# A change to a kernel

A Trainium2 kernel in Tile. Each change is traced through the code before it is run; then its result is given, and at the end why.

## The reference

~~~python
import math
import jax, jax.numpy as jnp
from jax import lax
import numpy as np
D_MODEL = 1024
BATCH = 1
SEQ = 1024
DEPTH = 1
CHUNK = 64
Q_BLOCK = 128
POOL_WINDOWS = (2, 4, 8, 16)
N_POOL_GROUPS = len(POOL_WINDOWS)
POOL_GROUP_DIM = D_MODEL // 8
POOL_DIM = N_POOL_GROUPS * POOL_GROUP_DIM
N_HEADS = 8
HEAD_DIM = D_MODEL // 16
V_HEAD_DIM = 2 * HEAD_DIM
QK_DIM = N_HEADS * 2 * HEAD_DIM
V_DIM = N_HEADS * V_HEAD_DIM
IN_DIM = POOL_DIM + 2 * QK_DIM + V_DIM
D_FF = 4 * D_MODEL
N_BRANCHES = 2
EPS = 1e-6
kernel_name = "hybrid_pool_diffattn_gated_encoder"
def rmsnorm(x, g):
    xf = x.astype(jnp.float32)
    y = xf * lax.rsqrt(jnp.mean(xf * xf, axis=-1, keepdims=True) + EPS)
    return (y * g.astype(jnp.float32)).astype(x.dtype)
def head_rmsnorm(x, g):
    xf = x.astype(jnp.float32)
    return xf * lax.rsqrt(jnp.mean(xf * xf, axis=-1, keepdims=True) + EPS) * g.astype(jnp.float32)
def alibi_slopes(n):
    return jnp.asarray(np.array([2.0 ** (-8.0 * (i + 1) / n) for i in range(n)], dtype=np.float32))
def pool_mixer(u, w_grp, scale):
    B, S, _ = u.shape
    uf = u.astype(jnp.float32).reshape(B, S, N_POOL_GROUPS, POOL_GROUP_DIM)
    csum = jnp.pad(jnp.cumsum(uf, axis=1), ((0, 0), (1, 0), (0, 0), (0, 0)))
    t = jnp.arange(S)
    pooled = []
    for g, w in enumerate(POOL_WINDOWS):
        lo = jnp.maximum(t + 1 - w, 0)
        win_sum = csum[:, 1:, g] - csum[:, lo, g]
        cnt = (t + 1 - lo).astype(jnp.float32)
        pooled.append(win_sum / cnt[None, :, None])
    mixed = jnp.stack(pooled, axis=2) - uf
    y = jnp.einsum('bsgc,gcd->bsgd', mixed, w_grp.astype(jnp.float32))
    return (y.reshape(B, S, POOL_DIM) * scale.astype(jnp.float32)).astype(u.dtype)
def diff_attention(q, k, v, g_q, g_k, lam, g_sub, lambda_init):
    B, S = q.shape[0], q.shape[1]
    qn = head_rmsnorm(q, g_q) * (HEAD_DIM ** -0.5)
    kn = head_rmsnorm(k, g_k)
    vf = v.astype(jnp.float32)
    lam = lam.astype(jnp.float32)
    slopes = alibi_slopes(N_HEADS)
    pos = jnp.arange(S)
    key_chunk = pos // CHUNK
    nb = S // Q_BLOCK
    q_blocks = qn.reshape(B, nb, Q_BLOCK, N_HEADS, 2, HEAD_DIM).transpose(1, 0, 2, 3, 4, 5)
    q_pos = pos.reshape(nb, Q_BLOCK)
    neg = jnp.finfo(jnp.float32).min
    def block(args):
        qblk, qp = args
        s = jnp.einsum('bqhid,bkhid->bihqk', qblk, kn)
        dist = jnp.abs(qp[:, None] - pos[None, :]).astype(jnp.float32)
        bias = -slopes[:, None, None] * dist
        allowed = key_chunk[None, :] <= (qp // CHUNK)[:, None]
        s = jnp.where(allowed, s + bias, neg)
        p = jax.nn.softmax(s, axis=-1)
        a = p[:, 0] - lam * p[:, 1]
        return jnp.einsum('bhqk,bkhe->bqhe', a, vf)
    o = lax.map(block, (q_blocks, q_pos))
    o = o.transpose(1, 0, 2, 3, 4).reshape(B, S, N_HEADS, V_HEAD_DIM)
    o = head_rmsnorm(o, g_sub) * (1.0 - lambda_init)
    return o.reshape(B, S, V_DIM).astype(v.dtype)
def setup_inputs(seed: int = 0) -> dict:
    key = jax.random.key(seed)
    ks = jax.random.split(key, 20)
    f32 = jnp.float32
    def nrm(k, shape, fan_in):
        return jax.random.normal(k, shape, f32) * (fan_in ** -0.5)
    def gain(k, shape):
        return 1.0 + 0.05 * jax.random.normal(k, shape, f32)
    return {
        "x": jax.random.normal(ks[0], (BATCH, SEQ, D_MODEL), f32),
        "g_mix": gain(ks[1], (DEPTH, D_MODEL)),
        "w_in": nrm(ks[2], (DEPTH, D_MODEL, IN_DIM), D_MODEL),
        "w_pool_grp": nrm(ks[3], (DEPTH, N_POOL_GROUPS, POOL_GROUP_DIM, POOL_GROUP_DIM), POOL_GROUP_DIM),
        "pool_scale": gain(ks[4], (DEPTH, POOL_DIM)),
        "g_q": gain(ks[5], (DEPTH, HEAD_DIM)),
        "g_k": gain(ks[6], (DEPTH, HEAD_DIM)),
        "lambda_qk": 0.1 * jax.random.normal(ks[7], (DEPTH, 4, HEAD_DIM), f32),
        "g_sub": gain(ks[8], (DEPTH, V_HEAD_DIM)),
        "w_branch_pool": nrm(ks[9], (DEPTH, POOL_DIM, D_MODEL), POOL_DIM),
        "w_branch_attn": nrm(ks[10], (DEPTH, V_DIM, D_MODEL), V_DIM),
        "w_gate": nrm(ks[11], (DEPTH, D_MODEL, N_BRANCHES * D_MODEL), D_MODEL),
        "b_gate": 0.01 * jax.random.normal(ks[12], (DEPTH, N_BRANCHES * D_MODEL), f32),
        "w_out": nrm(ks[13], (DEPTH, D_MODEL, D_MODEL), D_MODEL),
        "g_ffn": gain(ks[14], (DEPTH, D_MODEL)),
        "w_up": nrm(ks[15], (DEPTH, D_MODEL, D_FF), D_MODEL),
        "w_down": nrm(ks[16], (DEPTH, D_FF, D_MODEL), D_FF),
    }
def reference(x, g_mix, w_in, w_pool_grp, pool_scale, g_q, g_k, lambda_qk, g_sub,
              w_branch_pool, w_branch_attn, w_gate, b_gate, w_out, g_ffn, w_up, w_down):
    B, S, _ = x.shape
    for l in range(DEPTH):
        lambda_init = 0.8 - 0.6 * math.exp(-0.3 * l)
        h = rmsnorm(x, g_mix[l])
        z = h @ w_in[l]
        u_pool = z[..., :POOL_DIM]
        q = z[..., POOL_DIM:POOL_DIM + QK_DIM].reshape(B, S, N_HEADS, 2, HEAD_DIM)
        k = z[..., POOL_DIM + QK_DIM:POOL_DIM + 2 * QK_DIM].reshape(B, S, N_HEADS, 2, HEAD_DIM)
        v = z[..., POOL_DIM + 2 * QK_DIM:].reshape(B, S, N_HEADS, V_HEAD_DIM)
        y_pool = pool_mixer(u_pool, w_pool_grp[l], pool_scale[l])
        lq = lambda_qk[l].astype(jnp.float32)
        lam = jnp.exp(jnp.sum(lq[0] * lq[1])) - jnp.exp(jnp.sum(lq[2] * lq[3])) + lambda_init
        y_attn = diff_attention(q, k, v, g_q[l], g_k[l], lam, g_sub[l], lambda_init)
        gates = jax.nn.sigmoid(h @ w_gate[l] + b_gate[l])
        merged = (gates[..., :D_MODEL] * (y_pool @ w_branch_pool[l])
                  + gates[..., D_MODEL:] * (y_attn @ w_branch_attn[l]))
        x = x + merged @ w_out[l]
        h2 = rmsnorm(x, g_ffn[l])
        x = x + jnp.square(jax.nn.relu(h2 @ w_up[l])) @ w_down[l]
    return x
_drawn_inputs = setup_inputs
def setup_inputs(seed=0):
    import zlib
    import numpy as np
    out = dict(_drawn_inputs(seed))
    spreads = {}
    factors = {'pool_scale': 2.671, 'g_q': 2.828, 'g_k': 2.782, 'g_sub': 2.739, 'b_gate': 8.0}
    for name, (base, spread) in spreads.items():
        noise = np.random.default_rng([zlib.crc32(name.encode()), seed]).standard_normal(out[name].shape)
        drawn = base * np.exp(spread * noise) if base else spread * noise
        out[name] = __import__('jax').numpy.asarray(drawn.astype(out[name].dtype))
    for name, factor in factors.items():
        out[name] = (out[name] * factor).astype(out[name].dtype)
    return out
~~~

## The kernel

This version passes the check below. Parts that the changes do not touch are left out, as marked.

~~~python
from contextlib import ExitStack, contextmanager, nullcontext
import concourse.bass as bass
import concourse.tile as tile
from concourse import mybir
from concourse.masks import make_identity
from concourse._compat import with_exitstack
F32 = mybir.dt.float32
F32R = mybir.dt.float32r
I32 = mybir.dt.int32
AF = mybir.ActivationFunctionType
ALU = mybir.AluOpType
AX = mybir.AxisListType
PSUM = bass.MemoryType.PSUM
DRAM = bass.MemoryType.DRAM
P = 128
S = 1024
D = 1024
NT = S // P
NK = D // P
H = 8
HD = 64
POOLD = 512
WINDOWS = (2, 4, 8, 16)
EPS = 1e-6
# ... lines 25 to 29 left out
N_Q, N_QN = 2, 3
# ... lines 31 to 36 left out
N_W1, N_W2 = 9, 16
POOL_W = (3,)
# ... lines 39 to 47 stand in the diff
}
O_TAIL = "a0 70 n0 71 n1 72 n2 40 s0 n3 73 41 s1 42 t0 s2 43 t1 s3"
# ... lines 50 to 73 left out
):
    nc = tc.nc
    x, out = x[0], out[0]
    w_in, w_gate, w_out = w_in[0], w_gate[0], w_out[0]
    w_branch_pool, w_branch_attn = w_branch_pool[0], w_branch_attn[0]
    w_up, w_down, w_pool_grp = w_up[0], w_down[0], w_pool_grp[0]
    const = ctx.enter_context(tc.tile_pool(name="const", bufs=1))
    dram = ctx.enter_context(tc.tile_pool(name="dram", bufs=1, space=DRAM))
# ... lines 82 to 90 left out
    fq = attn.enter_context(tc.tile_pool(name="fq", bufs=1))
# ... lines 92 to 94 left out
    def pad(pool_, n):
        pool_.tile([P, n], F32, tag=f"pad{n}", name=f"pad{n}")
# ... lines 97 to 102 left out
    def ut(shape, dt, name):
        return up.tile(shape, dt, tag="U", name=name)
    def raw(shape, name):
        return rpool.tile(shape, F32, tag="raw", name=name)
    def f(ap):
        return ap.bitcast(F32)
    def split(hi, lo, src, lo_eng=None):
        made = nc.scalar.copy(hi, src)
        (lo_eng or nc.vector).tensor_tensor(lo, src, f(hi), op=ALU.subtract)
        return made
    def mm3(ps, lhs_hi, lhs_lo, rhs_hi, rhs_lo, first, last, more=False):
# ... lines 114 to 118 left out
    def wt(shape, name, dt=F32R):
# ... lines 120 to 123 left out
    def w_tile(shape, name, i, dt=F32R):
        return wpool.tile(shape, dt, tag=f"W{int(i)}", name=name, bufs=N_W // 2)
    def fw_tile(shape, name, dt=F32R):
        return fwpool.tile(shape, dt, tag="fw", name=name)
# ... lines 128 to 130 left out
        return fp.tile(shape, F32, tag="fr", name=name, bufs=N_FR)
    def fu_tile(name):
        return fq.tile([P, S], F32, tag="fu", name=name)
    loads = {}
    def load_rows(src, r0, c0, name, tile_fn):
        rw = raw([P, 2, 512], f"r{name}")
        loads[name[:2]] = nc.sync.dma_start(rw, src[r0 : r0 + 2 * P, c0 : c0 + 512].rearrange("(kk p) c -> p kk c", p=P))
        ws = []
        for j in range(2):
            w = tile_fn([P, 2, 512], f"w{name}_{j}")
            split(w[:, 0], w[:, 1], rw[:, j, :], nc.gpsimd)
            ws.append(w)
        return ws
    def load_split(src, r0, name, tile_fn):
        rw = raw([P, S], f"r{name}")
        nc.sync.dma_start(rw, src[r0 : r0 + P, :])
        ts = []
        for th in range(2):
            t = tile_fn([P, 2, 512], F32R, f"{name}_{th}", th)
            split(t[:, 0, :], t[:, 1, :], rw[:, th * 512 : (th + 1) * 512])
            ts.append(t)
        return ts
    def gate(gts, c):
        for gt, c0, c1 in gts:
# ... lines 155 to 161 left out
    identf = const.tile([P, P], F32, name="identf")
# ... lines 163 to 165 left out
    mhalf = const.tile([P, NT], F32, name="mhalf")
# ... lines 167 to 171 left out
    gs = const.tile([P, 1], F32, name="gs")
    zero = const.tile([P, 1], F32, name="zero")
    g_cols = const.tile([P, NK], F32, name="g_cols")
    y_dram = dram.tile([D, S], F32, name="y_dram")
    r_dram = dram.tile([H, S], F32, name="r_dram")
# ... lines 177 to 183 stand in the diff
    def norm_transpose(xt, gb, t, dst, hn, small, banks):
        th, c0 = t // 4, (t % 4) * P
        ss = small.tile([P, 1], F32, tag="ss", name=f"ss{t}", bufs=2)
        rs = small.tile([P, 1], F32, tag="rs", name=f"rs{t}", bufs=2)
        nc.scalar.activation(hn, xt, AF.Square, accum_out=ss)
        rsq(rs, ss, 1, 1.0 / D)
        for j in range(2):
            js = slice(j * 512, (j + 1) * 512)
# ... lines 192 to 230 left out
    def fill_proj(ws, th, name, bank_fn=fill_bank):
# ... lines 232 to 247 left out
        for th in range(2):
# ... lines 249 to 269 left out
            m = fq.tile([P, 2, 512], F32R, tag="mx", name=f"mix{g}_{th}")
# ... lines 271 to 280 left out
        for th in range(2):
# ... lines 282 to 289 left out
        for gen in [gate_cols(c) for c in (2 * NK - 2, 2 * NK - 1)] * 2:
            next(gen)
            yield
    def fillers():
        gate_units = gates()
        for _ in range(G_FIRST):
            next(gate_units)
            yield
        for g in range(4):
            for _ in pool_group(g):
                yield
                next(gate_units)
# ... lines 302 to 307 stand in the diff
        ps_o = ph.enter_context(tc.tile_pool(name="ps_o", bufs=1, space=PSUM))
        ps_t = ph.enter_context(tc.tile_pool(name="ps_t", bufs=N_T, space=PSUM))
        def s1(shape, dt, name, tag, bufs=1):
            return sp.tile(shape, dt, tag=tag, name=name, bufs=bufs)
# ... lines 312 to 315 left out
        def behind():
            with ExitStack() as stack:
                for ins in queued.values():
                    stack.enter_context(tc.issue_after(ins))
                yield
        def q(make, *args, **kw):
            if not in_turn[0]:
                return make(*args, **kw)
            with behind():
                done = make(*args, **kw)
            queued[done.ins.engine] = done.ins
            return done
# ... lines 328 to 334 stand in the diff
            xs[t] = htile([P, D], F32, f"x{t}", 1) if t < 2 else ut([P, D], F32, f"x{t}")
            for c in range(0, D, 512 if t < 2 else D):
                e = c + 512 if t < 2 else D
                loads[f"x{t}"] = q(nc.sync.dma_start, xs[t][:, c:e], x[t * P : (t + 1) * P, c:e])
# ... lines 339 to 341 left out
        def load_w(h, kp, raw_fn=raw):
            rw = raw_fn([P, 2, 384], f"rqkv{h}_{kp}")
# ... lines 344 to 363 left out
        KV = {}
# ... lines 365 to 383 left out
        gqk = sp.tile([P, 2, HD], F32, name="gqk")
        q(nc.sync.dma_start, gqk[:, 0, :], g_q[0].partition_broadcast(P))
# ... lines 386 to 392 stand in the diff
        row = {}
        def squares(t):
            hn = hn_tile(t)
            ss, s1_, rs = (sp.tile([P, 1], F32, name=f"{n}{t}") for n in ("ssa", "ssb", "rsa"))
# ... lines 397 to 400 left out
        def scale(t):
# ... lines 402 to 438 left out
        def split_k(k, hi=True):
# ... lines 440 to 476 left out
        split_h(0, 3, h0[1])
# ... lines 478 to 484 stand in the diff
        split_h(1, 2, h1[1])
# ... lines 486 to 502 left out
        def distances():
            di = ut([P, S], I32, "di")
            nc.gpsimd.iota(di, pattern=[[-1, S]], base=S - P, channel_multiplier=1)
            nc.scalar.activation(dist, di, AF.Abs)
            nc.gpsimd.memset(dist[0:64, S - 64 : S], MASKED)
        def columns():
# ... lines 509 to 514 stand in the diff
            nc.vector.tensor_reduce(ls, lp, axis=AX.X, op=ALU.add)
            nc.scalar.activation(ls, ls, AF.Exp)
            nc.vector.scalar_tensor_tensor(
                nlam, ls[:, 1:2], -LAMBDA_INIT, ls[:, 0:1], op0=ALU.add, op1=ALU.subtract
            )
        lp = sp.tile([P, 2, HD], F32, name="lp")
        ls = sp.tile([P, 2], F32, name="ls")
        nlam = sp.tile([P, 1], F32, name="nlam")
        st = {}
# ... lines 524 to 537 stand in the diff
            st[h, t] = {"z": z}
            for k in range(NK):
                l_hi = hT[k // 2, th, 0][:, k % 2, c0 : c0 + P]
                l_lo = hT[k // 2, th, 1][:, k % 2, c0 : c0 + P]
                w = Wh[h][k]
                mm3(z[:, 0:384], l_hi, l_lo, w[:, 0, :], w[:, 1, :], k == 0, k == NK - 1)
# ... lines 544 to 556 stand in the diff
                qn,
                z[:, 0:256].rearrange("p (a b) -> p a b", a=4),
# ... lines 559 to 572 stand in the diff
                qn = st[h, t + j]["qn"]
# ... lines 574 to 577 left out
            Q = sp.tile([P, 2, 2, 2 * P], F32R, tag="Q", name=f"Q{h}_{t}", bufs=N_Q)
            halves = (slice(0, HD), slice(HD, P))
            c1 = c0 + 2 * P
# ... lines 581 to 589 stand in the diff
                nc.scalar.copy(Q[other, m, 1, :], q)
            for j in range(2):
                st[h, t + j]["Q"] = Q[:, :, :, j * P : (j + 1) * P]
            yield
        def stage_scores(h, t):
            K, Q = KV[h][0], st[h, t]["Q"]
# ... lines 596 to 599 left out
            else:
                s = [ut([P, S], F32, f"s{h}_{t}_{i}") for i in range(2)]
            nm = sp.tile([P, 2, 2], F32, tag="nm", name=f"nm{h}_{t}", bufs=3)
            Z = Zs[h]
# ... lines 604 to 629 stand in the diff
                    yield
# ... lines 631 to 637 stand in the diff
                nc.vector.tensor_scalar(zero, Z[:, 1, t : t + 1], 0.0, None, op0=ALU.mult)
            st[h, t]["a"] = s[0]
            yield
        def new_AT(h, p):
            views, groups = {}, []
            for j in range(0, 2 * p + 2, 4):
                if 2 * p + 2 - j >= 4:
                    hi = ut([P, 4, 256], F32R, f"AT{h}_{p}_{j}h")
                    lo = ut([P, 4, 256], F32R, f"AT{h}_{p}_{j}l")
                else:
                    b = ut([P, 2, 2, 256], F32R, f"AT{h}_{p}_{j}")
                    hi, lo = b[:, 0], b[:, 1]
# ... lines 650 to 727 left out
        def stage(w, g):
# ... lines 729 to 745 left out
            elif w == "R" and t == NT - 1:
                yield from stage_norm(h)
            elif w == "W" and t == 0 and h:
# ... lines 749 to 777 stand in the diff
                if LX[t] == g:
                    load_x(t)
            for t in range(1, NT):
# ... lines 781 to 783 left out
            if g == G_DIST:
                with behind():
# ... lines 786 to 793 stand in the diff
                    i = g - tok[1]
                    gens[tok] = stage(tok[0], i) if 0 <= i < N else iter(())
                next(gens[tok], None)
            for gen in gens.values():
                for _ in gen:
                    pass
            while made < F_UNITS and made < (g - F_FROM) * F_PACE:
                next(units)
# ... lines 802 to 812 stand in the diff
    def vt(shape, dt, name):
        return vpool.tile(shape, dt, tag="V", name=name)
# ... lines 815 to 820 left out
    def ypt_tile(shape, dt, name, th):
        return htile(shape, dt, name, 0)
    def tmp(name):
        nbank[1] += 1
        return fr_tile([P, 512], name) if nbank[1] % 4 in (1, 2) else fo_tile(name)[:, 0:512]
    nbank.append(0)
# ... lines 827 to 834 stand in the diff
    def load_bp(d):
        rw = raw([P, 4, 2 * P], f"rbp{d}")
# ... lines 837 to 843 left out
    def half(d, th):
        return mp[d][:, th * 512 : (th + 1) * 512]
    def gated_pool(d):
# ... lines 847 to 849 left out
        w = ws_bp.pop(d)
        for th in range(2):
            ps = bank(f"bp{d}_{th}")
# ... lines 853 to 898 stand in the diff
            mm3(
                ps, wa[j][d][:, 0, c], wa[j][d][:, 1, c], *pair(by_[j][d]),
# ... lines 901 to 905 left out
    def merge(d, th, k, eng):
        ga = tmp(f"ga{d}_{th}")
        gate([(ga, th * 512, (th + 1) * 512)], NK + d)
        out_ = ga if k.space == PSUM else k
        nc.vector.tensor_tensor(out_, k, ga, op=ALU.mult)
        add(eng, half(d, th), half(d, th), out_)
# ... lines 912 to 936 stand in the diff
        b_product(X[i], "1", i)
        nc.scalar.copy(x1[i], X[i])
# ... lines 939 to 967 left out
    for i in range(4):
# ... lines 969 to 980 stand in the diff
        kw = {} if space is None else {"space": space}
        return stack.enter_context(
            tc.tile_pool(name=name, bufs=bufs, reuse_waits="tile", side=side, **kw)
# ... lines 984 to 989 left out
    pr2 = [pool_of(hs, "pr20", 1, side="right")]
    nt = pool_of(norms, "nt", 1, side="right")
    py = [pool_of(norms, f"py{i}", 1, side="right") for i in range(4)]
# ... lines 993 to 999 left out
    W_SRC = {
# ... lines 1001 to 1004 left out
        src, d0, dh = W_SRC[j]
        room = fw_tile if j in "67" else lambda shape, name: w_tile(shape, name, j not in "23")
# ... lines 1007 to 1011 left out
        c0 = t * P
# ... lines 1013 to 1022 left out
    def b_split(q, c0, src, eng):
        hi, lo = Bq[q]
        return split(hi[:, :, c0 : c0 + P], lo[:, :, c0 : c0 + P], src, eng)
# ... lines 1026 to 1029 left out
        nc.scalar.activation(sq, src, AF.Square, accum_out=squares[t][:, j : j + 1])
# ... lines 1031 to 1050 left out
    nd = dram.tile([4, P, 4, P], F32, name="nd")
    def first_half(t):
        b11, b21 = norm_turn(t, lambda j, name: o_bank(name, 2 * (t % 2) + j))
# ... lines 1054 to 1059 left out
    kept_b, turned = {}, {}
# ... lines 1061 to 1073 left out
    X = [o_bank(f"oX{t}", t) for t in range(4)]
# ... lines 1075 to 1116 left out
    for step in O_TAIL.split():
# ... lines 1118 to 1145 left out
    by = pool_of(mlp_ps, "by", 1, PSUM)
    bm = pool_of(mlp_ps, "bm", 1, PSUM)
    bx = pool_of(mlp_ps, "bx", 1, PSUM)
    def ev(name, shape=(P, 512)):
        return e1.tile(list(shape), F32, tag="ev", name=name)
# ... lines 1151 to 1153 left out
    def second_half(t, after=None):
        c0 = (t - 4) * P
# ... lines 1156 to 1158 left out
        t1, t2 = (ev(f"{n}_{t}", (P, 4, P)) for n in ("t1", "t2"))
        T1s[t] = t1
        cs = slice(c0, c0 + P)
        sub(dve, t1, kept_b[t][:, 0], f(Bq["11"][0][:, :, cs]))
# ... lines 1163 to 1169 stand in the diff
            if q == "T1":
                b_split(q, c0, T1s[t], dve)
            elif q == "T3":
                sub(dve, t3, b22, t3)
                b_split(q, c0, t3, dve)
# ... lines 1175 to 1183 stand in the diff
        (n, q): dram.tile([P, 2, 512], F32, name=f"ud{n}_{q}") for n in U_NAMES for q in range(NP // 2)
    }
    SIDES = {
# ... lines 1187 to 1191 left out
    def u_product(ps, j, a):
        hi, lo = Bq[SIDES[j][1]]
# ... lines 1194 to 1205 left out
    def up_pair(p):
        cols_p = w_up[:, p * 2 * P : (p + 1) * 2 * P].rearrange("(kk p) (i c) -> i p kk c", p=P, i=2)
        def load(i, pool_):
# ... lines 1209 to 1215 stand in the diff
        X = bx.tile([P, 512], F32, tag="X", name=f"X{p}", bufs=4)
        Y = (by if p % 2 else bx).tile([P, 512], F32, tag="Y", name=f"Y{p}")
        u_product(X, "1", a_op(p, "11", A["11"], dve))
# ... lines 1219 to 1227 left out
        def store(name, src, queue=nc.sync):
            queue.dma_start(ud[name, p // 2][:, p % 2, :], src)
# ... lines 1230 to 1236 stand in the diff
                [P, 4, P], F32, tag="sm", name=f"s{i}_{p}"
# ... lines 1238 to 1252 left out
        U3 = ev(f"U3_{p}")
# ... lines 1254 to 1263 left out
        s1 = ev(f"us1_{p}")
# ... lines 1265 to 1281 left out
        for _ in range(2 - p):
# ... lines 1283 to 1287 left out
    for p, q in enumerate(("T1", "T3", "22", "T4")):
        if p > 1:
            next(pairs[p])
        if q == "T3":
# ... lines 1292 to 1299 stand in the diff
    e2 = [pool_of(hs, "e20", 2, side="right")]
    pr2.append(pool_of(hs, "pr21", N_R2 - 1, side="right"))
    e2.append(pool_of(hs, "e21", N_E2 - 2, side="right"))
    now, tc.cur_priority = tc.cur_priority, body
    for _ in pairs[0]:
# ... lines 1305 to 1313 left out
        for _ in pairs[p]:
# ... lines 1315 to 1320 left out
    puo = pool_of(ctx, "puo", 8, side="right")
# ... lines 1322 to 1324 left out
    pwo = pool_of(ctx, "pwo", 8)
    pd = pool_of(ctx, "pd", 1)
    bd = pool_of(ctx, "bd", 1, PSUM)
    wd = w_down.rearrange("(q i ab p) c -> ab p q i c", i=2, ab=2, p=P)
# ... lines 1329 to 1337 left out
        r = prws[0 if first else 1].tile([P, 2, 512], F32, tag="rw", name=f"wd{j}_{q}_{ab}{dh}")
        nc.sync.dma_start(r, wd[ab, :, q, :, dh * 512 : (dh + 1) * 512])
        return r
    def second(j, q):
        if j == "1":
            b11[q] = quarter(j, q, 0, 0)
            return b11[q]
        if j == "5":
            return T1s[q]
        if j == "2":
            return quarter(j, q, 1, 0)
        if j == "3":
            return quarter(j, q, 1, 1)
        if j == "6":
            b22 = quarter(j, q, 1, 1)
            T2s[q] = kept("T2", q)
            sub(dve, T2s[q], b22, T1s[q])
            return T2s[q]
        if j == "7":
            b22, b12 = quarter(j, q, 1, 1), quarter(j, q, 0, 1)
            sub(dve, b22, b22, b12)
            return b22
        b21 = quarter(j, q, 1, 0)
        sub(dve, b21, b21, T2s[q])
        return b21
    b11 = {}
    def t1_made(q):
        b12 = quarter("t", q, 0, 1)
        T1s[q] = kept("T1", q)
        sub(dve, T1s[q], b12, b11.pop(q))
    def operands(j, q):
        nraw[0] += 1
# ... lines 1370 to 1376 stand in the diff
        return out_
    def d_step(banks, j, q, ops, ts):
# ... lines 1379 to 1386 left out
    def d_product(banks, j, last=False, early={}):
# ... lines 1388 to 1400 left out
        r = pd.tile([P, 512], F32, tag="yr", name=f"{name}{t}{dh}", bufs=3)
        nc.sync.dma_start(r, yd[t * P : (t + 1) * P, dh * 512 : (dh + 1) * 512])
        return r
    def with_residual(banks, name, th, dh):
        got = []
        for t in range(4):
            k = keep(f"{name}{t}")
# ... lines 1408 to 1418 stand in the diff
    early = {q: operands("1", q) for q in range(3)}
    tc.cur_priority = now
    DX = four("a")
# ... lines 1422 to 1432 left out
    U3 = with_residual(DX, "U3y", 1, 0)
    finish_out(DX, z5, 1, 1)
    d_product(DZ, "3")
# ... lines 1436 to 1442 stand in the diff
]
_OUTS = [((1, 1024, 1024), "float32")]
def kernel(**inputs):
# ... lines 1446 to 1452 left out
    for name in _INS:
        a = _np.ascontiguousarray(inputs[name])
        arrays[f"in_{name}_dram"] = a
        args.append(nc.dram_tensor(f"in_{name}_dram", a.shape, _mybir.dt.from_np(a.dtype), kind="ExternalInput").ap())
    for i, (shape, dtype) in enumerate(_OUTS):
        dt = _mybir.dt.from_np(_np.dtype(dtype))
        args.append(nc.dram_tensor(f"out_{i}_dram", shape, dt, kind="ExternalOutput").ap())
# ... lines 1460 to 1464 left out
~~~

## The check

Each version is built for the chip and then run in the instruction-level simulator with its race detector on. The run must end, and the outputs must be finite and agree with the reference within bounds. A version can fail by a data race, a semaphore race, a deadlock, NaN or inf, wrong values, a read of memory that it has not written, or a refusal by the build. The simulator fills memory that was never written with NaN and refuses most reads of bytes that still belong to an earlier tile. Tile gives a tile its slot at its first write; tiles of one tag take their slots in the order in which the code first writes them, while other ready work may be reordered; a deadlock over slots is found when the kernel is built.

## Change 1, to the kernel above

~~~diff
--- before.py
+++ after.py
@@ -39,9 +39,12 @@
 G_DIST, G_COLS = 3, 2
 O = "B1 C2 H7 D4 R8 E5 F6 W-2 A0"
 ORDER = [(w[0], int(w[1:])) for w in O.split()]
-G_FIRST, G_Z = 13, 13
+G_FIRST, G_Z = 9, 13
 F_FROM, F_PACE, F_UNITS = 4, 0.5, 34
-SUM_FROM, SUM_T = 8, (1, 3, 5)
+SUM_AT = [35, 37, 47, 49, 51, 53, 55, 65]
+DIG_AT = {6: 'fu', 8: 'mx', 10: 'fu', 12: 'mx', 14: 'fu', 16: 'mx', 18: 'fu', 20: 'mx'}
+DIG_AT.update({g: 'r' for g in (9, 11, 13, 17, 19, 21, 29, 31)})
+Y_AT = {16 * e + 25 + 2 * c: (e, c) for e in range(3) for c in range(2)}
 A_RAW = {
     "1": lambda d: (d, 0), "2": lambda d: (d + 4, 0), "6": lambda d: (d, 0), "5": lambda d: (d, 1),
     "3": lambda d: (d + 4, 0), "7": lambda d: (d, 1), "4": lambda d: (d + 4, 1),
@@ -177,7 +180,9 @@
     p_dram = dram.tile([POOLD, S], F32, name="p_dram")
     g_dram = dram.tile([2 * D, S], F32, name="g_dram")
     yd = dram.tile([S, D], F32, name="yd")
-    w_sum = {n: [dram.tile([S // 2, D], F32, name=f"{n}_sum{i}") for i in range(2)] for n in "ao"}
+    w_sum = {"o": [dram.tile([S // 2, D], F32, name=f"o_sum{i}") for i in range(2)]}
+    w_dig = dram.tile([P, 4, 4, 2, 512], F32, name="w_dig")
+    y_sets = [dram.tile([P, 4, 512], F32, name=f"ys{i}") for i in range(7)]
     def rsq(dst, ss, n, c):
         nc.vector.tensor_scalar(dst, ss, c, EPS, op0=ALU.mult, op1=ALU.add)
         nc.gpsimd.tensor_tensor(dst, dst, mhalf[:, :n], op=ALU.pow)
@@ -302,6 +307,41 @@
                 yield
         for _ in gate_units:
             yield
+    def add(eng, out_, a, b):
+        eng.tensor_tensor(out_, a, b, op=ALU.add)
+    def sub(eng, out_, a, b):
+        eng.tensor_tensor(out_, a, b, op=ALU.subtract)
+    dve, pool = nc.vector, nc.gpsimd
+    def y_pair(e, c):
+        cs = slice(c * 256, (c + 1) * 256)
+        r = (raw if e < 3 else utf)([P, 4, 256], f"yr{e}_{c}")
+        rb4 = (raw if e < 3 else utf)([P, 4, 256], f"yb{e}_{c}")
+        rbs = [rb4[:, 2 * i : 2 * i + 2, :] for i in range(2)]
+        for i, rb in enumerate(rbs):
+            d = 2 * e + i
+            nc.sync.dma_start(
+                r[:, 2 * i : 2 * i + 2, :],
+                y_dram[d * P : (d + 1) * P, :].rearrange("p (j w) -> p j w", j=2)[:, :, cs],
+            )
+            nc.sync.dma_start(
+                rb, r_dram[d : d + 1, :].rearrange("o (j w) -> o j w", j=2)[:, :, cs].to_broadcast([P, 2, 256])
+            )
+        yield
+        for i, rb in enumerate(rbs):
+            b = r[:, 2 * i : 2 * i + 2, :]
+            dve.scalar_tensor_tensor(b, b, gs, rb, op0=ALU.mult, op1=ALU.mult)
+        yield
+        b11, b12, b21, b22 = (r[:, i, :] for i in range(4))
+        t3, t2, t4 = rbs[0][:, 0, :], rbs[0][:, 1, :], rbs[1][:, 0, :]
+        sub(dve, t3, b22, b12)
+        sub(dve, b12, b12, b11)
+        sub(dve, t2, b22, b12)
+        sub(dve, t4, b21, t2)
+        for i, t in enumerate((b11, b12, b21, b22, t3, t2, t4)):
+            nc.sync.dma_start(y_sets[i][:, e, cs], t)
+        yield
+    def utf(shape, name):
+        return ut(shape, F32, name)
     with ExitStack() as ph:
         sp = ph.enter_context(tc.tile_pool(name="sp", bufs=1))
         ps_s = ph.enter_context(tc.tile_pool(name="ps_s", bufs=N_S, space=PSUM))
@@ -328,7 +368,7 @@
         def utf(shape, name):
             return ut(shape, F32, name)
         def kv_tiles(h):
-            K = [ut([P, 2, 512], F32R, f"K{h}_{i}") for i in range(2)]
+            K = [ut([P, S], F32R, f"K{h}_{i}") for i in range(2)]
             V = [ut([P, 4, 2, P], F32R, f"V{h}_{i}") for i in range(2)]
             KV[h] = (K, V)
         def load_x(t):
@@ -386,7 +426,8 @@
         q(nc.sync.dma_start, gqk[:, 1, :], g_k[0].partition_broadcast(P))
         load_x(2)
         load_x(3)
-        gg = sp.tile([P, HD], F32, name="gg")
+        gg2 = sp.tile([P, 2, HD], F32, name="gg2")
+        gcol = sp.tile([P, 1], F32, name="gcol")
         hT.update(alloc_T(htile, "hT", 0))
         gmb = ut([P, D], F32, "gmb")
         halves = [slice(0, 512), slice(512, D)]
@@ -478,7 +519,8 @@
         split_k(7)
         split_h(1, 0, h1[0])
         h1.append(turn(1, 1))
-        q(dve.scalar_tensor_tensor, gg, gqk[:, 0, :], HD ** -0.5, gqk[:, 1, :], op0=ALU.mult, op1=ALU.mult)
+        q(dve.scalar_tensor_tensor, gg2[:, 0, :], gqk[:, 0, :], HD ** -0.5, gqk[:, 1, :], op0=ALU.mult, op1=ALU.mult)
+        q(dve.tensor_copy, gg2[:, 1, :], gg2[:, 0, :])
         split_h(1, 1, h1[0])
         squares(2)
         scale(2)
@@ -509,6 +551,8 @@
             cols_ps = ps_t.tile([P, 512], F32, tag="tr", name="cols_ps")
             nc.tensor.transpose(cols_ps[:, 0:32], rows, identf[0:32, 0:32])
             nc.vector.tensor_copy(cols, cols_ps[:, 0:32])
+            nc.tensor.transpose(cols_ps[:, P : 2 * P], gg2.rearrange("p a b -> p (a b)"), identf)
+            nc.vector.tensor_copy(gcol, cols_ps[:, P : P + 1])
             nc.vector.tensor_scalar(gs, cols[:, 20:21], 1.0 - LAMBDA_INIT, None, op0=ALU.mult)
         def small_params():
             nc.vector.tensor_tensor(lp, lqk[:, 0:4:2, :], lqk[:, 1:4:2, :], op=ALU.mult)
@@ -524,14 +568,16 @@
         ATs = {}
         Zs = {}
         SS = {}
-        gghs = {}
+        sq = sp.tile([P, 4, HD + 1], F32, name="sq")
+        nc.gpsimd.memset(sq[:, :, HD : HD + 1], EPS)
+        gghs, scored, powered, exped = {}, [None], [None], [None]
         def head_start(h):
-            gghs[h] = sp.tile([P, HD], F32, tag="ggh", name=f"ggh{h}", bufs=2)
-            with behind():
-                nc.gpsimd.tensor_scalar(gghs[h], gg, -(2.0 ** (h + 1)), None, op0=ALU.mult)
             kv_tiles(h)
             Zs[h] = sp.tile([P, 2, NT], F32, tag="Z", name=f"Z{h}", bufs=2)
             SS[h] = sp.tile([P, NT], F32, tag="SS", name=f"SS{h}", bufs=2)
+            gghs[h] = sp.tile([P, 1], F32, tag="ggh", name=f"ggh{h}", bufs=2)
+            if h == 0:
+                pad(sp, 32)
         def stage_qkv(h, t):
             th, c0 = t // 4, (t % 4) * P
             z = ps_z.tile([P, 512], F32, tag="z", name=f"z{h}_{t}")
@@ -544,13 +590,14 @@
                 yield
         def stage_prep(h, t):
             th = t // 4
-            V, ggh = KV[h][1], gghs[h]
+            V = KV[h][1]
             z = st[h, t]["z"]
-            sq = s1([P, 256], F32, f"sq{h}_{t}", "sq")
             ms = sp.tile([P, 4], F32, tag="ms", name=f"ms{h}_{t}", bufs=3)
-            nc.scalar.activation(sq, z[:, 0:256], AF.Square)
-            nc.vector.tensor_reduce(ms, sq.rearrange("p (a b) -> p a b", a=4), axis=AX.X, op=ALU.add)
-            rsq(ms, ms, 4, 1.0 / HD)
+            nc.scalar.activation(
+                sq[:, :, 0:HD], z[:, 0:256].rearrange("p (a b) -> p a b", a=4), AF.Square, scale=HD ** -0.5
+            )
+            nc.vector.tensor_reduce(ms, sq, axis=AX.X, op=ALU.add)
+            powered[0] = nc.gpsimd.tensor_tensor(ms, ms, mhalf[:, 0:4], op=ALU.pow)
             split(V[th][:, t % 4, 0, :], V[th][:, t % 4, 1, :], z[:, 256:384])
             qn = s1([P, 4, HD], F32, f"qn{h}_{t}", "qn", N_QN)
             nc.vector.tensor_tensor(
@@ -559,14 +606,13 @@
                 ms.unsqueeze(2).broadcast_to([P, 4, HD]),
                 op=ALU.mult,
             )
-            nc.gpsimd.tensor_tensor(
-                qn[:, 2:4, :], qn[:, 2:4, :], ggh.unsqueeze(1).broadcast_to([P, 2, HD]), op=ALU.mult
-            )
             st[h, t] = {"qn": qn}
             yield
         def stage_qkT(h, t):
-            th, c0 = t // 4, (t % 4) * P
-            K = KV[h][0][th]
+            c0 = t * P
+            if t == 0:
+                nc.gpsimd.tensor_scalar(gghs[h], gcol, -(2.0 ** (h + 1)), None, op0=ALU.mult)
+            K = KV[h][0]
             tr = ps_t.tile([P, 512], F32, tag="tr", name=f"tk{h}_{t}")
             tk = tr.rearrange("p (s t q) -> p s t q", s=2, t=2)
             for j in range(2):
@@ -581,9 +627,10 @@
             for m in range(2):
                 own, other = halves[m], halves[1 - m]
                 q, k = tr[own, 0 : 2 * P], tr[own, 2 * P : 4 * P]
-                k_hi, q_hi = K[own, m, c0:c1], Q[own, m, 0, :]
-                nc.scalar.copy(k_hi, k)
-                nc.vector.tensor_tensor(K[other, m, c0:c1], k, f(k_hi), op=ALU.subtract)
+                k_hi, q_hi = K[m][own, c0:c1], Q[own, m, 0, :]
+                g = gghs[h][own]
+                nc.scalar.activation(k_hi, k, AF.Copy, scale=g)
+                nc.vector.scalar_tensor_tensor(K[m][other, c0:c1], k, g, f(k_hi), op0=ALU.mult, op1=ALU.subtract)
                 nc.scalar.copy(q_hi, q)
                 nc.vector.tensor_tensor(Q[other, m, 0, :], q, f(q_hi), op=ALU.subtract)
                 nc.vector.tensor_tensor(Q[own, m, 1, :], q, f(q_hi), op=ALU.subtract)
@@ -604,26 +651,27 @@
             o0 = S - P - P * t
             for i in range(2):
                 last = None
-                for c in range(0, n, 512):
-                    w = min(512, n - c)
+                step = 384 if t == 4 else 512
+                for b, c in enumerate(range(0, n, step)):
+                    w = min(step, n - c)
                     sc = ps_s.tile([P, 512], F32, tag="sc", name=f"sc{h}_{t}_{i}_{c}")
-                    rhs = K[c // 512][:, i, 0:w]
+                    rhs = K[i][:, c : c + w]
                     dst = sc[:, 0:w]
                     if w == P:
                         rhs = rhs.unsqueeze(1).broadcast_to([P, 2, P])
                         dst = sc[:, 0 : 2 * P].rearrange("p (a b) -> p a b", a=2)
                     nc.tensor.matmul(dst, Q[:, i, 0, :], rhs, start=True, stop=False)
                     nc.tensor.matmul(dst, Q[:, i, 1, :], rhs, start=False, stop=True)
-                    acc = nm[:, i, c // 512 : c // 512 + 1]
+                    acc = nm[:, i, b : b + 1]
                     nc.vector.tensor_tensor_reduce(
                         out=s[i][:, c : c + w], in0=sc[:, 0:w], in1=dist[:, o0 + c : o0 + c + w],
                         scale=2.0 ** -(h + 1), scalar=BIG if last is None else last,
                         op0=ALU.add, op1=ALU.min, accum_out=acc,
                     )
                     last = acc
-                    if c + 512 < n:
+                    if c + step < n:
                         yield
-                nc.scalar.activation(
+                exped[0] = nc.scalar.activation(
                     s[i][:, 0:n], s[i][:, 0:n], AF.Exp, bias=last, scale=-1.0, accum_out=Z[:, i, t : t + 1]
                 )
                 if i == 0:
@@ -631,7 +679,7 @@
             cf = sp.tile([P, 1], F32, tag="cf", name=f"cf{h}_{t}", bufs=3)
             nc.vector.reciprocal(cf, Z[:, 1, t : t + 1])
             nc.vector.scalar_tensor_tensor(cf, cf, Z[:, 0, t : t + 1], nlam, op0=ALU.mult, op1=ALU.mult)
-            nc.vector.scalar_tensor_tensor(
+            scored[0] = nc.vector.scalar_tensor_tensor(
                 s[0][:, 0:n], s[1][:, 0:n], cf, s[0][:, 0:n], op0=ALU.mult, op1=ALU.add
             )
             if (h, t) == (H - 1, NT - 1):
@@ -749,29 +797,56 @@
                 for kp in range(NK // 2):
                     load_w(h, kp)
                     split_w(h, kp, nc.gpsimd)
+        y_gens = {}
         def weight_sums(n, d, c):
-            src, eng = w_branch_attn if n == "a" else w_out, nc.gpsimd
+            eng = nc.gpsimd
             r = raw([P, 4, 256], f"ws{n}{d}_{c}")
             def rows_of(t, d):
                 return t[d * P : (d + 1) * P, :].rearrange("p (j c) -> p j c", j=2)[:, :, c * 256 : (c + 1) * 256]
             for i in range(2):
-                nc.sync.dma_start(r[:, 2 * i : 2 * i + 2, :], rows_of(src, d + 4 * i))
+                nc.sync.dma_start(r[:, 2 * i : 2 * i + 2, :], rows_of(w_out, d + 4 * i))
             b11, b12, b21, b22 = (r[:, i, :] for i in range(4))
-            def put(op, out_, a, b):
-                eng.tensor_tensor(out_, a, b, op=op)
-            if n == "a":
-                put(ALU.add, b22, b12, b22)
-                put(ALU.subtract, b12, b11, b12)
-                put(ALU.subtract, b11, b22, b11)
-                put(ALU.subtract, b21, b21, b11)
-            else:
-                put(ALU.subtract, b11, b12, b11)
-                put(ALU.subtract, b12, b22, b12)
-                put(ALU.subtract, b22, b22, b11)
-                put(ALU.subtract, b21, b21, b22)
+            yield
+            sub(eng, b11, b12, b11)
+            sub(eng, b12, b22, b12)
+            sub(eng, b22, b22, b11)
+            sub(eng, b21, b21, b22)
             for i in range(2):
                 nc.sync.dma_start(rows_of(w_sum[n][i], d), r[:, 2 * i : 2 * i + 2, :])
-        sums = [(n, d, c) for n in "ao" for d in range(4) for c in range(2)]
+            yield
+        def item_tile(name, room):
+            if room == "r":
+                return raw([P, 8, P], name)
+            return fq.tile([P, S], F32, tag=room, name=name).rearrange("p (b c) -> p b c", b=8)
+        def weight_digits(e, c, room):
+            cs, eng = slice(c * P, (c + 1) * P), nc.gpsimd
+            t = item_tile(f"wd{e}_{c}", room)
+            for i in range(2):
+                d = 2 * e + i
+                nc.sync.dma_start(
+                    t[:, 2 * i : 2 * i + 2, :],
+                    w_branch_attn[d * P : (d + 1) * P, :].rearrange("p (j c) -> p j c", j=2)[:, :, cs],
+                )
+            yield
+            b11, b12, b21, b22 = (t[:, i, :] for i in range(4))
+            with tc.issue_after(powered[0].ins):
+                add(eng, b22, b12, b22)
+                sub(eng, b12, b11, b12)
+                sub(eng, b11, b22, b11)
+                sub(eng, b21, b21, b11)
+            yield
+            lo, hi = t[:, 0:4, :], t[:, 4:8, :]
+            with tc.issue_after(exped[0].ins):
+                nc.scalar.copy(hi.bitcast(F32R), lo)
+            yield
+            with tc.issue_after(powered[0].ins):
+                sub(eng, lo.bitcast(F32R), lo, hi)
+            for h, src in enumerate((hi, lo)):
+                nc.sync.dma_start(w_dig[:, e, :, h, cs], src)
+            yield
+        dig_gens = {}
+        sums = [("o", d, c) for d in range(4) for c in range(2)]
+        digs = [(e, c) for e in range(4) for c in range(4)]
         units, made = fillers(), 0
         for g in range(-2, N + 10):
             for t in range(4, NT):
@@ -786,8 +861,25 @@
                     distances()
             if g == G_COLS:
                 columns()
-            if g % 8 in SUM_T and sums and g >= SUM_FROM:
-                weight_sums(*sums.pop(0))
+            for a, gen in dig_gens.items():
+                if 0 < g - a < 4:
+                    next(gen)
+            if g in DIG_AT:
+                dig_gens[g] = weight_digits(*digs.pop(0), DIG_AT[g])
+                next(dig_gens[g])
+            if g in SUM_AT:
+                sum_gen = weight_sums(*sums.pop(0))
+                next(sum_gen)
+            if g - 1 in SUM_AT:
+                with tc.issue_after(powered[0].ins):
+                    next(sum_gen)
+            if g in Y_AT:
+                y_gens[g] = y_pair(*Y_AT[g])
+                next(y_gens[g])
+            for n in (1, 2):
+                if g - n in Y_AT:
+                    with tc.issue_after(scored[0].ins):
+                        next(y_gens[g - n])
             gens = {}
             for tok in ORDER:
                 if tok not in gens:
@@ -802,11 +894,6 @@
                 made += 1
         for _ in units:
             pass
-    def add(eng, out_, a, b):
-        eng.tensor_tensor(out_, a, b, op=ALU.add)
-    def sub(eng, out_, a, b):
-        eng.tensor_tensor(out_, a, b, op=ALU.subtract)
-    dve, pool = nc.vector, nc.gpsimd
     vpool = attn.enter_context(tc.tile_pool(name="vpool", bufs=N_V))
     pb = mix.enter_context(tc.tile_pool(name="pb", bufs=5, space=PSUM))
     nbank = [0]
@@ -827,8 +914,7 @@
     def o_bank(name, i):
         p, tag = ((ps_z, "z"), (ps_z, "z"), (ps_f, "f"), (pb, "b"))[i]
         return p.tile([P, 512], F32, tag=tag, name=name)
-    ypT = [load_split(p_dram, g * P, f"ypT{g}", ypt_tile) for g in range(4)]
-    mp, yr, ws_bp = [], [], {}
+    mp, ws_bp = [], {}
     def gate_tile(name, n):
         tag = "mx" if n % 2 else "fu"
         return fq.tile([P, S], F32, tag=tag, name=name)
@@ -853,46 +939,37 @@
             for k in range(4):
                 mm3(ps, w[:, 0, k, :], w[:, 1, k, :], *pair(ypT[k][th]), k == 0, k == 3)
             nc.vector.tensor_tensor(half(d, th), ps, gp[:, th * 512 : (th + 1) * 512], op=ALU.mult)
-    def load_y(d):
-        t = ut([P, S], F32, f"yr{d}")
-        nc.sync.dma_start(t, y_dram[d * P : (d + 1) * P, :])
-        for i in range(2):
-            js = slice(i * 512, (i + 1) * 512)
-            rb = tmp(f"rb{d}_{i}")
-            nc.sync.dma_start(rb, r_dram[d][js].partition_broadcast(P))
-            nc.vector.scalar_tensor_tensor(t[:, js], t[:, js], gs, rb, op0=ALU.mult, op1=ALU.mult)
-        yr.append(t)
-    def yh(d, th):
-        return yr[d][:, th * 512 : (th + 1) * 512]
-    T2 = [ut([P, 2, 512], F32, f"yT2_{i}") for i in range(2)]
-    def t2(d):
-        return T2[d // 2][:, d % 2]
-    BY = {
-        "1": lambda d: yh(d, 0), "2": lambda d: yh(d + 4, 0), "6": t2, "5": lambda d: yh(d, 0),
-        "7": lambda d: yh(d, 1), "3": lambda d: yh(d + 4, 1), "4": lambda d: yh(d + 4, 0),
-    }
-    WA = {
-        "1": (w_branch_attn, 0, 0), "2": (w_branch_attn, 4, 0), "6": (w_sum["a"][0], 0, 0),
-        "5": (w_sum["a"][1], 0, 1), "7": (w_sum["a"][0], 0, 1), "3": (w_sum["a"][1], 0, 0),
-        "4": (w_branch_attn, 4, 1),
-    }
+    BY = {"1": 0, "5": 1, "2": 2, "3": 3, "7": 4, "6": 5, "4": 6}
+    WA = {"1": (0, 0), "2": (1, 0), "4": (1, 1)}
+    W_DIG = {"6": 0, "7": 1, "3": 2, "5": 3}
     B_ORDER = "1265734"
     wa, by_ = {}, {}
     def wa_set(j):
-        src, d0, dh = WA[j]
         n = B_ORDER.index(j)
+        room = fw_tile if n % 3 == 0 else lambda shape, name: w_tile(shape, name, n % 3 == 1)
         wa[j] = []
-        for d in (0, 2):
-            wa[j] += load_rows(
-                src, (d0 + d) * P, dh * 512, f"a{j}_{d}", lambda shape, name: w_tile(shape, name, n % 2)
-            )
+        for e in (0, 2):
+            if j in WA:
+                i, dh = WA[j]
+                rw = raw([P, 2, 512], f"ra{j}_{e}")
+                rows_ = w_branch_attn[:, dh * 512 : (dh + 1) * 512].rearrange("(e i p) c -> p e i c", i=2, p=P)
+                nc.sync.dma_start(rw, rows_[:, e : e + 2, i, :])
+            for k in range(2):
+                w = room([P, 2, 512], f"wa{j}_{e + k}")
+                if j in WA:
+                    split(w[:, 0], w[:, 1], rw[:, k, :], nc.gpsimd)
+                else:
+                    nc.sync.dma_start(f(w), w_dig[:, e + k, W_DIG[j]])
+                wa[j].append(w)
     def by_set(j):
-        n = B_ORDER.index(j)
         by_[j] = []
-        for d in range(4):
-            t = (fw_tile if n % 2 else lambda shape, name: vt(shape, F32R, name))([P, 2, 512], f"by{j}_{d}")
-            split(t[:, 0, :], t[:, 1, :], BY[j](d))
-            by_[j].append(t)
+        for e in (0, 2):
+            rw = vt([P, 2, 512], F32, f"ry{j}_{e}")
+            nc.sync.dma_start(rw, y_sets[BY[j]][:, e : e + 2, :])
+            for k in range(2):
+                t = ut([P, 2, 512], F32R, f"by{j}_{e + k}")
+                split(t[:, 0, :], t[:, 1, :], rw[:, k, :])
+                by_[j].append(t)
     def b_product(ps, j, i):
         c = slice(i * P, (i + 1) * P)
         for d in range(4):
@@ -912,25 +989,25 @@
     def a_set(j, d):
         t = hp0[A_ROOM[j]].tile([P, 2, 512], F32R, tag="H", name=f"A{j}_{d}")
         a_sets.setdefault(j, []).append(t)
-        split(t[:, 0, :], t[:, 1, :], half(*A_RAW[j](d)))
-    a_sets = {}
+        lo = t[:, 1, :], half(*A_RAW[j](d)), f(t[:, 0, :])
+        nc.scalar.copy(t[:, 0, :], lo[1])
+        a_last[0] = nc.vector.tensor_tensor(*lo, op=ALU.subtract)
+    a_sets, a_last = {}, [None]
     load_bp(0)
+    ypT = [load_split(p_dram, g * P, f"ypT{g}", ypt_tile) for g in range(4)]
     for d in range(NK):
         if d % 2 == 0 and d + 2 < NK:
             load_bp(d + 2)
         gated_pool(d)
-        load_y(d)
-        if d == 3:
+        if d < 2:
+            for _ in y_pair(3, d):
+                pass
+        if d == 4:
             wa_set("1")
+        if d == 5:
             by_set("1")
-            for e in range(4):
-                sub(dve, yh(e, 0), yh(e, 1), yh(e, 0))
     wa_set("2")
     by_set("2")
-    for d in range(4):
-        sub(dve, t2(d), yh(d + 4, 1), yh(d, 0))
-        sub(dve, yh(d + 4, 0), yh(d + 4, 0), t2(d))
-        sub(dve, yh(d, 1), yh(d + 4, 1), yh(d, 1))
     X = [pb.tile([P, 512], F32, tag="b", name=f"bX{i}") for i in range(4)]
     x1 = kept4("bx1")
     for i in range(4):
@@ -969,12 +1046,13 @@
         b_product(Z[i], "3", i)
         add(dve, U2[i], Z[i], U2[i])
         merge(i, 1, U2[i], pool)
-        add(dve, half(i, 1), half(i, 1), half(i + 4, 1))
-        sub(dve, half(i, 0), half(i, 1), half(i, 0))
     for i in range(4):
         b_product(X[i], "4", i)
         merge(i + 4, 0, X[i], dve)
         a_set("2", i)
+    for i in range(4):
+        add(dve, half(i, 1), half(i, 1), half(i + 4, 1))
+        sub(dve, half(i, 0), half(i, 1), half(i, 0))
         sub(dve, half(i + 4, 0), half(i + 4, 0), half(i, 0))
     attn.close()
     def pool_of(stack, name, bufs, space=None, side=None):
@@ -1163,7 +1241,12 @@
         sub(dve, t1, t1, f(Bq["11"][1][:, :, cs]))
         sub(dve, t2, kept_b[t][:, 1], t1)
         T2_made[t] = b_split("T2", c0, t2, dve)
+    T4s = {}
     def combine(q):
+        if q == "T1":
+            for t in range(4, NT):
+                T4s[t] = ev(f"t4_{t}", (P, 4, P))
+                nc.sync.dma_start(T4s[t], nd[t - 4])
         for t in range(4, NT):
             c0 = (t - 4) * P
             t3, b22 = kept_b[t][:, 0], kept_b[t][:, 1]
@@ -1175,9 +1258,9 @@
             elif q == "22":
                 b_split(q, c0, b22, dve)
             else:
-                nc.sync.dma_start(b22, nd[t - 4])
-                sub(dve, b22, b22, t3)
-                b_split(q, c0, b22, dve)
+                t4 = T4s[t]
+                sub(dve, t4, t4, t3)
+                b_split(q, c0, t4, dve)
     NP = w_up.shape[1] // 256
     U_NAMES = ("11", "12", "22", "S1", "S2", "S3", "S4")
     ud = {
@@ -1209,7 +1292,7 @@
             r = pool_.tile([P, NK, P], F32, tag="rw", name=f"wu{p}_{i}")
             with ExitStack() as later:
                 if p < 4:
-                    later.enter_context(tc.issue_after(loads["o5"].ins))
+                    later.enter_context(tc.issue_after(loads["o4" if p else "o7"].ins))
                 nc.sync.dma_start(r, cols_p[i])
             return {f"{i + 1}{j + 1}": r[:, 4 * j : 4 * j + 4, :] for j in range(2)}
         A = load(0, pr1)
@@ -1230,7 +1313,7 @@
         finish("11", Y, x1)
         store("11", C["11"], nc.scalar)
         yield
-        A.update(load(1, pr2[p % 3 > 0]))
+        A.update(load(1, pr2[p > 0 and p % 3 != 1]))
         yield
         S1, S2, S3, S4 = (
             (e2[1] if p % 3 and p != 1 else e2[0] if i > 2 else es).tile(
@@ -1292,8 +1375,6 @@
             body = tc.cur_priority
         with ExitStack() as later:
             if p:
-                later.enter_context(tc.issue_after(turned[NT - 1].ins))
-            if q == "T4":
                 later.enter_context(tc.issue_after(T2_made[NT - 1].ins))
             combine(q)
     norms.close()
@@ -1370,7 +1451,7 @@
         ur = purs[nraw[0] > 2 and nraw[0] % 2].tile([P, 2, 512], F32, tag="ur", name=f"ur{j}_{q}")
         nc.sync.dma_start(ur, ud[SIDES[j][0], q])
         out_ = []
-        for n, src, pool_ in (("u", ur, puo), ("w", second(j, q), pwo)):
+        for n, src, pool_ in (("u", ur, puo), ("w", second(j, q), puo if (j, q) == ("1", 0) else pwo)):
             hi, lo = (pool_.tile([P, 2, 512], F32R, tag="op", name=f"{n}{j}_{q}{x}") for x in "hl")
             split(hi, lo, src, dve)
             out_ += [hi, lo]
@@ -1408,11 +1489,15 @@
             add(dve, k, banks[t], residual(name, 4 * th + t, dh))
             got.append(k)
         return got
-    def finish_out(banks, parts, th, dh):
+    def finish_out(banks, parts, th, dh, last=False):
         for t in range(4):
-            add(dve, parts[t], banks[t], parts[t])
             r0 = (4 * th + t) * P
-            nc.sync.dma_start(out[r0 : r0 + P, dh * 512 : (dh + 1) * 512], parts[t])
+            n = 256 if last and t == 3 else 512
+            for c in range(0, 512, n):
+                add(dve, parts[t][:, c : c + n], banks[t][:, c : c + n], parts[t][:, c : c + n])
+                (nc.scalar if c else nc.sync).dma_start(
+                    out[r0 : r0 + P, dh * 512 + c : dh * 512 + c + n], parts[t][:, c : c + n]
+                )
     def four(tag):
         return [bd.tile([P, 512], F32, tag=tag, name=f"D{tag}{t}", bufs=4) for t in range(4)]
     now, tc.cur_priority = tc.cur_priority, last_pair
@@ -1436,7 +1521,7 @@
     finish_out(DZ, U2, 0, 1)
     DV = four("a")
     d_product(DV, "4", True)
-    finish_out(DV, U3, 1, 0)
+    finish_out(DV, U3, 1, 0, True)
 _INS = [
     "x", "g_mix", "w_in", "w_pool_grp", "pool_scale", "g_q", "g_k", "lambda_qk", "g_sub",
     "w_branch_pool", "w_branch_attn", "w_gate", "b_gate", "w_out", "g_ffn", "w_up", "w_down",
~~~

### Trace

1. The diff, hunk by hunk.
 - Constants: `G_FIRST` becomes 9; `SUM_AT`, `DIG_AT` and `Y_AT` are new.
 - DRAM: `w_dig` and seven `y_sets`; the "a" sums go away.
 - `add`, `sub`, `dve`, `pool` move up; `y_pair` and an outer `utf` are new.
 - K becomes two `[P, S]` tiles, one per m.
 - `gg2`, `gcol` replace `gg`, with a second transpose into `cols_ps`; `ggh` becomes `[P, 1]`; `sq` becomes persistent `[P, 4, 65]`.
 - The k gain moves from `qn` to the PSUM evacuation.
 - Scores use a chunk of 384 at t=4.
 - `weight_sums` becomes a generator; `weight_digits` is added, with tags `raw`, `fu`, `mx`.
 - The g loop drives these generators.
 - The mixing phase reads `y_sets` and `w_dig`; the slots of `wa` and `by` change.
 - Updates of `half` move; `a_set` is written out.
 - `T4s` tiles, `loads` keys, the `pr2` index, one `puo` operand, and the split last store.

2. Does a generator run out? `weight_digits` has four yields: after the loads, the adds, the copy and the stores. It is called at a, then for g-a = 1, 2, 3, so four calls. `weight_sums` has two yields and gets two calls; `y_pair` has three and gets three. `DIG_AT` has 8+8 = 16 entries against 4*4 items, and `SUM_AT` has 8 against 8. The last sum call is at g=66, and the loop reaches N+9 = 73. All the counts agree.

3. Are the anchors set? `powered[0]` is set by the prep stage B from g=1 and first used at g=7. By a guess at the stage letters, `exped[0]` is set by E from g=5; it is first used at g=8. `scored[0]` is first used at g=26. Each names an instruction traced earlier, so no edge points forward. For the raw item at g=31, the last subtraction at g=34 follows prep index 32, head 4. That needs head 4's weights, which `load_w` traces at g=30, before that raw tile. The edge makes no circle.

4. Do the digit items collide with the fillers in the single-slot `fu` and `mx`? Fillers obey `made < (g - F_FROM) * F_PACE`. The tenth unit, the first of `pool_group` with `G_FIRST = 9`, needs g-4 > 18, so g=23. The last `fu` item starts at 18 and ends at 21. The last `mx` item starts at 20, and its final call is at g=23, above the fillers in the loop body. Successive items of one tag are four steps apart and finish at a+3. Whether `gate_cols` uses these tags is left out.

5. Is `y_pair` early? Head 2e+1 reaches stage R with t=7 at g = 16e+15+8 = 16e+23, and `Y_AT` begins at 16e+25. For e=2 the times are 57 and 59; e=3 runs after the loop for d=0,1, before `by_set("1")` at d=5. The DRAM objects are pool tiles, so dependencies are tracked. Every column is covered: c gives 0:256 and 256:512, e gives 0..3.

6. The algebra of y. `t3 = b22-b12`; `b12 = b12-b11`; `t2 = b22-b12`; `t4 = b21-t2`. The old code made T1 = b12-b11, T2 = b22-T1, T4 = b21-T2, T3 = b22-b12. The stored order is 11, T1, 21, 22, T3, T2, T4, and `BY` maps 1,5,2,3,7,6,4 to 0..6. The scratch reuses rb after its two multiplications, ordered by the tile's accesses.

7. The contraction is now split by even and odd blocks. Does the weight side match? `weight_digits` takes row block `2 * e + i`, and `wa_set` uses "(e i p) c" with i. The digits: b22'=b12+b22, b12'=b11-b12, b11'=b22'-b11, b21'=b21-b11'. The old table gave 6→11', 7→12', 3→21', 5→22'; `W_DIG` gives 0,1,2,3. Both sides agree.

8. `w_dig` holds hi and lo. The copy writes `hi.bitcast(F32R)`, then lo becomes lo-hi as F32R. The reload is `nc.sync.dma_start(f(w), ...)`, F32 on both sides, so the queue does not cast; the Trainium skill's DMA page ties a cast to GpSimd issue and says that a float32r destination always casts. Bits of rounded values arrive unchanged. Whether the builder asks more of a float32r matmul operand filled by DMA is not stated, so a residue of risk stays.

9. Normalisation: Square with scale 0.125 gives x²/64. Column 64 holds `EPS` from the memset, and the sum over 65 is mean+EPS; pow by `mhalf` follows, as `rsq` did. The activation writes only 0:64, so the EPS column survives every reuse.

10. The gain: `gg2` holds gg twice over 128 columns, so its transpose puts gg[p mod 64] in column 0, copied to `gcol` at g=2. By a like guess, `gghs[0]` is made at g=4. `k_hi` is Copy with scale g, and the low part is k*g - k_hi. The two SBUF inputs, `g` and `k_hi`, start on the same partitions `own`; k is the only PSUM tensor input. The scalar pointer has 64 partitions like k. ScalarE takes a `[P, 1]` scale pointer. The product is the former q·k with the same factor.

11. K layout: the writer uses `K[m][own, c0:c1]`, c0 = t*128; the reader uses `K[i][:, c : c + w]`. For t=0, w=128 takes the broadcast path. For t=4, n=640 gives chunks 384 and 256, with `acc` at b=0,1 and one yield as before. For t=7, the chunks are 512 and 512. Both K tiles now take U slots at t=0 rather than at t=0 and 4. The count of U is left out, so this pressure cannot be summed.

12. `sp` bytes, each slot padded to 32: sq 1024→1056, ggh 512→64, gg 256→512, gcol +32, pad +128. The net is zero.

13. Mixing phase: `wa` rotates fw, W1, W0. Set n=3 reuses what n=0 held, and fw already had to hold four live `by` tiles. `by` takes eight U slots for two sets, where ten (`yr`, `T2`) stood before. V needs two tiles per set, not four.

14. The moved lines: `half(i,1) += half(i+4,1)` and the two subtractions now follow `a_set("2", i)`, which reads `half(i+4, 0)` before it changes. Product 4 merges only into `half(i+4, 0)`. Each final value is the same.

15. `T4s`: four ev tiles load at "T1". The t2 tiles are released by T2 splits already traced, and the t1 tiles by T1 splits that need no T4 tile. The arithmetic nd - t3 is unchanged. `T2_made[7]` exists, since `combine("T1")` already needs `T1s[7]`.

16. `pr2`: p=0,1,4 use index 0; p=2,3 use index 1. p=3 is stepped like p=2, which used index 1 before. The `loads` keys "o4" and "o7" come from left-out lines. `puo` holds 3*2+2 = 8 early operands of 8, and the product frees q=0 first.

17. Last store: halves of 256, from sync and scalar queues, touch disjoint columns.

18. Nothing printed fails. The riskiest new access is the reload of `w_dig` into float32r tiles; `f(w)` keeps it a plain copy and the earlier rounding keeps its values right. Next come U slots and key order, in unprinted lines. The forecast is a pass.

Verdict before the run: it passes the check (chance of passing: 77 in 100).

### Result

The version passed the check.

## Why change 1 passed

A near version gave wrong values:

~~~text
output 0 (1, 1024, 1024): relative error 8.019e-01 (under 2e-2 is asked for); farthest at (0, 228, 909): 10.895548820495605 for -2.3987960815429688
~~~

From that version to this one (the hunks that bear on the fault; 7 others are left out):

~~~diff
--- before.py
+++ after.py
@@ -334,5 +337,5 @@
         sub(dve, b12, b12, b11)
         sub(dve, t2, b22, b12)
-        sub(dve, t4, t2, b21)
+        sub(dve, t4, b21, t2)
         for i, t in enumerate((b11, b12, b21, b22, t3, t2, t4)):
             nc.sync.dma_start(y_sets[i][:, e, cs], t)
~~~

The place where it could most easily have broken is the sign of one Strassen-type operand. `y_pair` builds the y side of product "4". The removed code formed it as `sub(dve, yh(d + 4, 0), yh(d + 4, 0), t2(d))`, that is b21 minus T2. `BY` sends "4" to index 6, the last stored tile, t4. `WA` still pairs it with the untouched lower right weight block, `"4": (1, 1)`, and `merge(i + 4, 0, X[i], dve)` adds the result without a sign change. So `sub(dve, t4, b21, t2)` is the line that keeps it right.

The near version had `sub(dve, t4, t2, b21)`, with the same merge and weight. Product 4 then enters negated, and only `half(i + 4, 0)` takes it, which is token half 0. The message fits: finite values, relative error 8.019e-01, farthest at token 228, below 512. Feature 909 tells little, since `w_out` and the feed-forward layer mix features.

The seven other hunks between the two versions are not printed here, so their algebra cannot be compared on this page. The sign is the one printed difference, and it is enough to give wrong values of this kind. The rule comes from the code's own algebra. A run with only the sign changed: not run.

On a chip. No chip run of this version is shown, and a pass in the simulator leaves that open.

The trace in hindsight. The forecast was right. Step 6 decided it: it compared all four y combinations with the removed lines, operand order included, and mapped them through `BY`; step 7 did the same for the weights.



Of the stage letters only R and W show in the printed code, so "set by the prep stage B from g=1" and "`exped[0]` is set by E from g=5" (step 3) and "`gghs[0]` is made at g=4" (step 10) are guesses; by the left-out lines `exped[0]` is set by D from g=4, and `gghs[0]` is made at g=3. Step 11 left the U count open, step 4 the tags of `gate_cols`, step 16 the `loads` keys. Step 13 counts eight U tiles for `by` but omits the four of the two `y_pair(3, d)` calls. The pass settles for the checker these slot and order doubts and step 8's doubt about float32r operands filled by a plain DMA.

To carry over. When the precomputed operands of a Strassen-type product are moved or rewritten, compare each subtraction's operand order with the removed line, then follow it through the index table to its weight partner and the sign of the final add.
